# A change to a kernel

A Trainium2 kernel in raw Bass for eight cores. Each change is traced through the code before it is run; then its result is given, and at the end why.

## The inputs

From the reference program:

~~~python
D_MODEL = 1024
BATCH = 1
SEQ = 512
DEPTH = 1
NORM_EPS = 1e-6
RW_HEADS = 8
RW_HEAD_DIM = 64
RW_WIDTH = RW_HEADS * RW_HEAD_DIM
DECAY_LORA = 64
AAA_LORA = 64
GATE_LORA = 160
RW_GN_EPS = 64e-5
RW_SHIFT_WIDTH = 3 * RW_WIDTH + DECAY_LORA + AAA_LORA + GATE_LORA
MLA_HEADS = 8
QK_NOPE = 64
QK_ROPE = 32
V_DIM = 64
Q_LORA = 384
KV_LORA = 256
ROPE_BASE = 10000.0
Q_BLOCK = 128
ATTN_SCALE = 1.0 / math.sqrt(QK_NOPE + QK_ROPE)
IN_WIDTH = RW_SHIFT_WIDTH + Q_LORA + KV_LORA + QK_ROPE + 2 * D_MODEL
PEER_HEADS = 8
N_KEYS = 128
N_EXPERTS = N_KEYS * N_KEYS
PEER_TOPK = 16
D_QUERY = 256
TOKEN_BLOCK = 128
kernel_name = "hybrid_rwkv7_mla_peer_block"
~~~

The reference program's inputs, by name, type and shape, before any split over the cores:

~~~text
x: float32 [1, 512, 1024]
positions: int32 [1, 512]
norm1_w: float32 [1024]
w_in: float32 [1024, 4544]
rw_mu: float32 [1824]
rw_w0: float32 [512]
rw_w2: float32 [64, 512]
rw_a0: float32 [512]
rw_a2: float32 [64, 512]
rw_g2: float32 [160, 512]
rw_k_k: float32 [512]
rw_k_a: float32 [512]
rw_r_k: float32 [8, 64]
rw_ln_w: float32 [512]
rw_ln_b: float32 [512]
rw_w_o: float32 [512, 1024]
mla_q_norm_w: float32 [384]
mla_w_uq: float32 [384, 768]
mla_kv_norm_w: float32 [256]
mla_w_ukv: float32 [256, 1024]
mla_qn_nope_w: float32 [64]
mla_qn_pe_w: float32 [32]
mla_kn_nope_w: float32 [64]
mla_kn_pe_w: float32 [32]
mla_w_o: float32 [512, 1024]
w_out: float32 [1024, 1024]
norm2_w: float32 [1024]
peer_w_query: float32 [1024, 2048]
peer_sub_keys: float32 [8, 2, 128, 128]
peer_u: float32 [16384, 1024]
peer_v: float32 [16384, 1024]
~~~

## The kernel

This version passes the check below. Parts that the changes do not touch are left out, as marked.

~~~python
from contextlib import ExitStack
import numpy as np
import concourse.bass as bass
from concourse import mybir
F32 = mybir.dt.float32
F16 = mybir.dt.float16
I32 = mybir.dt.int32
U32 = mybir.dt.uint32
ALU = mybir.AluOpType
ACT = mybir.ActivationFunctionType
AX = mybir.AxisListType
NCORES = 8
P = 128
T = 512
D = 1024
KT = D // P
EPS = 1e-6
RW = 512
RT = RW // P
C = 64
NCH = T // C
NPR = NCH * RT
HALF = [slice(0, 64), slice(64, 128)]
GN_EPS = 64e-5
Q_LORA, KV_LORA, ROPE = 384, 256, 32
QT, KVT = Q_LORA // P, KV_LORA // P
HEADS, NOPE, QK = 8, 64, 96
PAIRS = HEADS // 2
TT = T // P
PH, NK, TOPK = 8, 128, 16
# ... lines 31 to 33 left out
WHOLE = PICKS - SPLIT
# ... lines 35 to 43 stand in the diff
        ("qn_pe_w", ROPE, 1), ("kn_pe_w", ROPE, 1), ("inv_freq", P, 1)]
VEC_AT = {name: sum(t for _, _, t in VECS[:n]) for n, (name, _, _) in enumerate(VECS)}
NV = sum(t for _, _, t in VECS)
LEVELS = [1, 2, 4, 8, 16, 32]
# ... lines 48 to 51 left out
CONST_AT = {name: (sum(c for _, c in CONSTS[:n]), cols) for n, (name, cols) in enumerate(CONSTS)}
# ... lines 53 to 56 left out
        at, cols = CONST_AT[name]
# ... lines 58 to 63 left out
    half = ROPE // 2
# ... lines 65 to 81 left out
def in_order(names):
    return {name: n + 1 for n, name in enumerate(names.split())}
def chained(eng, sem):
    n = [0]
    def link(ins):
        n[0] += 1
        ins.then_inc(sem, 1)
        eng.wait_ge(sem, n[0])
# ... lines 90 to 96 left out
def phase_trunk(nc, k, io):
    ps, own, small = k.ps, OWN, k.small
    fold, ident, ones, head_ones = map(k.const, ("fold_twice", "ident", "ones", "head_ones"))
    fold = fold[:, 0:C]
    head_rows, row_heads, QUARTER = head_ones[:, 48:80], k.const("row_heads"), [slice(32 * n, 32 * n + 32) for n in range(4)]
    rope = slice(0, ROPE)
    LAST = NCH - 1
    NRAW, NPART = 3, 3
# ... lines 105 to 107 left out
    raw, rstd_rows, diff, wa, xw = k.view(80, [T + 1]), k.view(82.25, [T]), k.view(86, [T]), k.view(88, [T]), k.view(122, [KT, T])
    x, xn, sq, total = k.view(90, [KT, T]), k.view(106, [KT, T]), k.view(146.25, [KT, T]), k.view(162.25, [2, T])
    pos, turns, red, ang = k.view(166.25, [P], I32), k.view(166.75, [P]), k.view(167.25, [P]), k.view(167.75, [P])
    folded = [k.view(168.25 + n / 2, [P]) for n in range(2)]
    g2a, g2b = k.view(194.25, [RW]), k.view(38, [RW])
    w2a2, narrow_w = k.view(26, [RW]), {"kpe": k.view(28, [KT, ROPE]), "gd1": k.view(31, [KT, ROPE])}
    sg, rk = k.view(25, [2, C]), k.view(24, [RT, C])
    mu_part, own_part = small[:, 8:23], small[:, 48:63]
# ... lines 116 to 122 stand in the diff
    GR = 4
    GP = NPR // GR
    AakT, Kt = ([k.view(base + 2 * s, [GP, C]) for s in range(2)] for base in (64, 80))
    Vt = [k.view(88, [GP, C]), k.view(38, [GP, C])]
    ArkT, ArbT, Vt_last = k.view(20, [RT, C]), k.view(24, [RT, C]), k.view(50, [RT, C])
# ... lines 128 to 133 stand in the diff
    down_sq, k_sq = k.view(122, [KVT, T]), [k.view(kb, [T]) for kb in (26, 194.25, 38, 144)]
    k_rows = k_sq[0]
    w_ukv, w_uqn, w_uqp = k.view(72, [KVT, 2 * HEADS * NOPE]), k.view(80, [QT, HEADS * NOPE]), k.view(86, [QT, HEADS * ROPE])
    qn, qn_sq, qn_sd, q_bd, qpe = (k.view(64 + kb, shape) for kb, shape in ((0, [PAIRS, C]), (1, [PAIRS, C]), (2, [PAIRS, C]), (3, [PAIRS, P]), (5, [HEADS, C])))
    q_down_sq, q_down_rstd = k.view(128, [QT, C]), k.view(25.5, [C])
    qpe_sq, qpe_sd, turned = (k.view(kb, [HEADS, C]) for kb in (142, 88, 48))
    kpe_sq, kpe_turned = k.view(126, [T]), k.view(144, [T])
# ... lines 141 to 150 left out
    NT, NB = len(TILES), 3
    T_AT = {name: n for n, name in enumerate(TILES)}
    tile_dst = {"wa": wa, "kpe": kpe, "gd0": sg[:, 0], "gd1": sg[:, 1]}
    tile_mu = {"wa": 12, "gd0": 13, "gd1": 14}
# ... lines 155 to 164 left out
    shifted = [name for name in TILES if name in tile_mu]
    S_AT = {name: n for n, name in enumerate(shifted)}
    NPL = len(PLAIN)
# ... lines 168 to 174 left out
    scale = float(1.0 / np.sqrt(QK))
    RATE = float(np.exp(-0.5))
    def level_mask(name, rows, n):
        m = k.const(name)[rows]
        return m.unsqueeze(1).to_broadcast([m.shape[0], n, C])
    def group(x, g):
        return x[:, g * GP:(g + 1) * GP]
    def bank(n, rows=slice(0, P), cols=GP * C):
        return ps[rows, n, 0:cols].rearrange("p (n t) -> p n t", t=C)
    def unit_part(first_bank, half, part_):
        return ps[:, first_bank + half].rearrange("p (n x t) -> p n x t", x=2, t=C)[:, :, part_]
# ... lines 186 to 189 left out
    def sides(x, g, half):
        at_ = g * GP + half * (GP // 2)
        return x[:, at_:at_ + GP // 2]
# ... lines 193 to 200 left out
    def own_view(n, at_=0):
        return ps[:, n, at_:at_ + RT * C].rearrange("p (j t) -> p j t", t=C)
    NX, LAG = (len(LEVELS) - 2) * GR, 2
    with nc.Block() as block:
        S = lambda names: map(k.sem, names.split())
        x_ld, w_ld, gate_ld, w_out_ld = ([k.sem(f"{name}{s}") for s in range(n)] for name, n in (
            ("x_ld", KT // 2), ("w_ld", NRAW), ("gate_ld", KT), ("w_out_ld", KT // 2)))
        small_ld, vec_ld, lora_ld, ukv_ld, up_ld, mask_ld, w_b_ld, w_a_ld = S(
            "small_ld vec_ld lora_ld ukv_ld up_ld mask_ld w_b_ld w_a_ld")
# ... lines 210 to 217 stand in the diff
        L_ready, ea_ready, ex_in, ex_ready, neg_ready, chain, pool_chain, ang_ready, rope_ready = S(
            "L_ready ea_ready ex_in ex_ready neg_ready chain pool_chain ang_ready rope_ready")
        kk_ready, am_ready, kp_ready, at_ready, kn_ready, decay_ready, bt_ready, kt_ready, fold_ready, q_zero, rk_ready, rk_done, rt_own_ready = S(
            "kk_ready am_ready kp_ready at_ready kn_ready decay_ready bt_ready kt_ready fold_ready q_zero rk_ready rk_done rt_own_ready")
        kK_done, V_done, bB_done, RV_done, KV_done, own_pairs_done = S(
# ... lines 223 to 230 stand in the diff
            "k_done k_out k_ss_done k_inv_done k_ready v_done v_out")
        kpe_folded, kpe_out, k_rows_ready = S("kpe_folded kpe_out k_rows_ready")
# ... lines 233 to 240 stand in the diff
        @block.sync
        def _(sp):
            def x_load(n):
                sp.dma_start(x[:, n], io["xT"][n * P:(n + 1) * P, :]).then_inc(x_ld[n // 2], 16)
            def w_load(n):
                sp.dma_start(ring[n % NRAW], io["w_in"][n]).then_inc(w_ld[n % NRAW], 16)
# ... lines 247 to 249 left out
            for n in range(2, KT):
# ... lines 251 to 256 stand in the diff
                    if old in PLAIN:
                        sp.wait_ge(tile_done, T_AT[old] + 1)
# ... lines 259 to 327 left out
        def _(pe):
# ... lines 329 to 357 left out
            def project_plain(n, steps):
                for f in steps:
                    if n == 0:
                        pe.wait_ge(xw_ready, f + 1)
                    if f == 0:
                        pe.wait_ge(w_ld[n % NRAW], 16)
                    last = pe.matmul(ps[:, bank_of(TILES[n])], ring[n % NRAW][:, f], xw[:, f], start=f == 0, stop=f == KT - 1)
                if f == KT - 1:
                    last.then_inc(tile_done, 1)
# ... lines 367 to 374 left out
            for t in range(TT):
# ... lines 376 to 383 stand in the diff
                        pe.matmul(ps[:, 4, t:t + 1], down_sq[:, f, t * P:(t + 1) * P], ones[:, 0:1], start=f == 0, stop=f == KVT - 1)
                for t in range(TT):
                    pe.matmul(ps[:, 4, TT + t:TT + t + 1], kpe_sq[rope, t * P:(t + 1) * P], ones[rope, 0:1], start=True, stop=True)
                for f in range(QT):
                    last = pe.matmul(ps[:, 4, C:2 * C], ones, q_down_sq[:, f], start=f == 0, stop=f == QT - 1)
                last.then_inc(mla_pe, 1)
            def kv_columns():
# ... lines 391 to 403 left out
            def lora_pairs(first):
                for j in (first, first + 1):
                    cols = slice(j * P, (j + 1) * P)
                    pe.matmul(ps[:, 4 + j % 2], w2a2[0:64, cols], wa[0:64], start=True, stop=True).then_inc(z_done, 1)
                    pe.matmul(ps[:, 6 + j % 2], w2a2[64:128, cols], wa[64:128], start=True, stop=True).then_inc(za_done, 1)
            for n, name in enumerate(TILES):
# ... lines 410 to 412 left out
                if name == "k2":
                    pe.wait_ge(lora_ld, 96)
# ... lines 415 to 445 stand in the diff
            pe.matmul(ps[:, 2, 0:RT * C], head_ones, rk.rearrange("p j t -> p (j t)"), start=True, stop=True).then_inc(rk_done, 1)
            def products(bank_, stationary, moving, n, s_at, m_at):
                for q in range(n):
                    for e in range(2):
                        last = pe.matmul(ps[HALF[e], bank_, q * C:(q + 1) * C], stationary[HALF[e], s_at + q], moving[HALF[e], m_at + q], start=True, stop=True)
                return last
            def crossed_products(bank_, stationary, moving, n=GP, s_at=0, from_home=False):
                for q in range(n):
                    for e in range(2):
                        o = crossed(q, e)
                        rows, out = (HALF[e], HALF[o]) if from_home else (HALF[o], HALF[e])
# ... lines 457 to 473 left out
            pe.wait_ge(rt_own_ready, 1)
# ... lines 475 to 481 stand in the diff
            for g in range(GR):
                for side, first_bank, done_ in ((kt, 0, kK_done), (None, 4, V_done), (bt, 2, bB_done)):
# ... lines 484 to 493 left out
                    else:
# ... lines 495 to 502 stand in the diff
                            for e in range(2):
# ... lines 504 to 509 stand in the diff
                    pe.wait_ge(RV_out, g)
                else:
                    pe.wait_ge(mla_act, MLA_ACT["qd_sd"])
                crossed_products(4, AakT[g % 2], Vt[g % 2]).then_inc(RV_done, 1)
                pe.wait_ge(K_out, 2 * g + 2)
# ... lines 515 to 521 stand in the diff
                    pe.wait_ge(Vt_out, GR)
# ... lines 523 to 561 left out
            def qpe_swap():
                pe.wait_ge(mla_dve, MLA_DVE["qpe_normed"])
                pe.wait_ge(mla_act, MLA_ACT["qpe_sd"])
                pe.matmul(ps[rope, 7], k.const("rope_swap")[rope], qpe[rope].rearrange("p h t -> p (h t)"), start=True, stop=True).then_inc(mla_pe, 1)
# ... lines 566 to 572 stand in the diff
# ... lines 573 to 594 left out
# ... lines 595 to 601 stand in the diff
# ... lines 602 to 604 left out
            def second_product(m):
                g = m % GR
# ... lines 607 to 613 stand in the diff
                    pe.wait_ge(t_out, GR + m)
# ... lines 615 to 660 left out
            def values(j):
                pe.wait_ge(pt_out, j + 1)
# ... lines 663 to 669 stand in the diff
                        last = pe.matmul(ps[HALF[e], 3, 0:C], V[:, t, h * C:(h + 1) * C], probsT[:, j % 2, t, HALF[e]], start=t == 0, stop=t == TT - 1)
# ... lines 671 to 677 stand in the diff
# ... lines 678 to 744 left out
        def _(act):
            def split_hi(n):
                if n >= NT:
                    return
                name = TILES[n]
                if name in NARROW:
                    act.wait_ge(lora_ld, 96)
                else:
                    s = streamed.index(name)
                    act.wait_ge(w_ld[s % NRAW], 16 * (s // NRAW + 1))
                if n >= NPL + NPART:
                    act.wait_ge(tile_done, n - NPART + 1)
                act.activation(w_hi[:, part_of(name), :, 0:tile_m(name)], tile_raw(name), ACT.Copy, scale=SCALE).then_inc(w_hi_ready, 1)
# ... lines 758 to 767 left out
            for n in range(NPL, NPL + NPART - 1):
                split_hi(n)
# ... lines 770 to 775 stand in the diff
                for j in (first, first + 1):
                    act.wait_ge(z_done, j + 1)
                    act.activation(lw[:, j], ps[:, 4 + j % 2], ACT.Sigmoid, bias=k.vec("rw_w0", j)).then_inc(sw_ready, 1)
                for j in (first, first + 1):
                    act.wait_ge(za_done, j + 1)
# ... lines 781 to 795 stand in the diff
                if name == "r1":
# ... lines 797 to 802 left out
                if name == "r2":
                    act.activation(ex[:, :], ex[:, :], ACT.Exp, scale=-RATE).then_inc(ex_ready, 1)
                    act.wait_ge(kk2_done, 1)
                    act.activation(kk_rows, ps[:, 4], ACT.Sqrt).then_inc(norm_ready, 1)
# ... lines 807 to 829 stand in the diff
                split_hi(n + NPART - 1)
                act.wait_ge(tile_done, n + 1)
                out, m = ps[0:tile_m(name), bank_of(name)], tile_m(name)
                if name not in shifted:
                    if name == "kpe":
                        act.activation(kpe_parts, ps[:, bank_of(name)], ACT.Copy).then_inc(out_ready, 1)
                    else:
                        act.activation(tile_dst[name][0:m], out[:, 1:C + 1] if is_own(name) else out, ACT.Copy, scale=1 / SCALE).then_inc(out_ready, 1)
                else:
                    if T_AT[name] == NPL:
                        act.wait_ge(mu_ready, 1)
# ... lines 841 to 850 stand in the diff
                    act.wait_ge(KV_done, g - 1)
                act.activation(by_parity(Vt[g % 2]), two_banks(6), ACT.Copy).then_inc(Vt_out, 1)
                for first_bank, dst, at_, done_, theirs, ours in ((0, Kt[g % 2], 0, kK_done, ak_out, K_out), (2, Bt, g, bB_done, ab_out, B_out)):
# ... lines 854 to 859 left out
                    for half in (1, 0):
# ... lines 861 to 866 stand in the diff
                    act.activation(Vt_last[:, ::2], Vt[g % 2][:, GP - RT::2], ACT.Copy)
# ... lines 868 to 895 left out
            for n in range(NX + GR + LAG):
                if n < NX + GR:
                    act.wait_ge(x_done, n + 1)
# ... lines 899 to 904 stand in the diff
# ... lines 905 to 934 left out
            act.activation(mixedT[:, 2:4], ps[:, 0, 0:2 * P].rearrange("p (i c) -> p i c", c=P), ACT.Copy).then_inc(tail_act, 1)
# ... lines 936 to 947 stand in the diff
                    dve.wait_ge(w_hi_ready, n - NPL + 1)
                    dve.scalar_tensor_tensor(w_lo[:, part_of(name), :, 0:m], tile_raw(name), SCALE, w_hi[:, part_of(name), :, 0:m],
                                             ALU.mult, ALU.subtract).then_inc(w_lo_ready, 1)
# ... lines 951 to 968 left out
            dve.reciprocal(small[:, 0:4], small[:, 4:8]).then_inc(rinv_ready, 1)
# ... lines 970 to 977 stand in the diff
                    dve.tensor_tensor(x_lo[:, n - 1], xn[:, n - 1], x_hi[:, n - 1], ALU.subtract).then_inc(lo_ready, 1)
# ... lines 979 to 1027 stand in the diff
                    for j in range(RT):
                        dve.scalar_tensor_tensor(rk[:, j], k.r[:, j], k.vec("rw_r_k", j), kp_own[:, j], ALU.mult, ALU.mult).then_inc(rk_ready, 1)
# ... lines 1030 to 1037 left out
            def token_shift(name):
                m, dst = tile_m(name), tile_dst[name]
                mu = mu_part[0:m, tile_mu[name]:tile_mu[name] + 1]
                dve.wait_ge(out_ready, T_AT[name] - NPL + 1)
# ... lines 1042 to 1047 stand in the diff
                plain_shift(name)
# ... lines 1049 to 1055 stand in the diff
            dve.wait_ge(rk_done, 1)
            dve.wait_ge(mix_done, len(shifted))
            dve.tensor_tensor(k.bonus[:, :, :], own_view(2), v[:, :, own], ALU.mult)
            dve.wait_ge(out_ready, NT - NPL)
            dve.wait_ge(own_pairs_done, 1)
            dve.tensor_tensor(ArkT, bank(5, cols=RT * C), level_mask("upto", slice(0, P), RT), ALU.mult).then_inc(ark_out, 1)
# ... lines 1062 to 1069 stand in the diff
                    dve.wait_ge(RV_done, g - 1)
                for half in range(2):
                    if half:
# ... lines 1073 to 1105 stand in the diff
                    link(dve.tensor_tensor(kpe[rope], kpe[rope], k.cos[rope], ALU.mult))
                    dve.tensor_tensor(kpe[rope], kpe[rope], kpe_turned[rope], ALU.add).then_inc(mla_dve, 1)
# ... lines 1108 to 1135 left out
            for n in range(NX + GR + LAG):
                m = n - LAG
                g = m % GR
                if m >= 0:
                    dve.wait_ge(t_done, m + 1)
# ... lines 1141 to 1149 stand in the diff
                if j == 0:
# ... lines 1151 to 1223 left out
            dve.tensor_tensor(k.h, ps[:, 3], k.x_own, ALU.add)
# ... lines 1225 to 1230 stand in the diff
            for t, quarter in enumerate((0.0, 0.25)):
                table = folded[t]
# ... lines 1233 to 1249 left out
            pool.wait_ge(tile_done, NT)
# ... lines 1251 to 1262 stand in the diff
    h_sq, hw, hwT, hn = k.view(88, [T]), k.view(16, [T]), k.view(18, [RT, P]), k.view(38, [T])
# ... lines 1264 to 1276 left out
    rows = early + [k.view(kb, [2 * D]) for kb in (106, 122, 90, 162.25, 114, 146.25, 130, 186.25, 170.25)]
    NROWS = len(rows)
    ps = k.ps
# ... lines 1280 to 1285 left out
        q_done, q_out, qT_done, qT_out, sc_done, sc_out, rep_done, rep_out = map(
            k.sem, ("q_done", "q_out", "qT_done", "qT_out", "sc_done", "sc_out", "rep_done", "rep_out"))
# ... lines 1288 to 1497 left out
    half = ROPE // 2
# ... lines 1499 to 1504 left out
    for name, rows, tiles in VECS:
# ... lines 1506 to 1520 left out
    for group, start, tiles in (("r", 0, RT), ("k", RW, RT), ("v", 2 * RW, RT), ("q", q_at, QT), ("kv", kv_at, KVT)):
# ... lines 1522 to 1552 left out
        k.small = ctx.enter_context(nc.sbuf_tensor("small", [P, 68], F32))
        k.eps = ctx.enter_context(nc.sbuf_tensor("eps", [P, 2], F32))
        k.chunk_decay = ctx.enter_context(nc.sbuf_tensor("chunk_decay", [P, RT, NCH], F32))
        k.ps = ctx.enter_context(nc.psum_tensor("ps", [P, 8, 512], F32))
        def view(at_kb, shape, dtype=F32):
            words = int(np.prod(shape)) * mybir.dt.size(dtype) // 4
            at = int(at_kb * 256)
            a = arena[:, at:at + words]
            if dtype != F32:
                a = a.bitcast(dtype)
            if len(shape) > 1:
                names = "abcd"[:len(shape)]
                a = a.rearrange(f"p ({' '.join(names)}) -> p {' '.join(names)}", **dict(zip(names[1:], shape[1:])))
            return a
        k.view = view
        k.arena = arena
        k.r, k.g, k.bonus = (view(20 + n, [RT, C]) for n in range(3))
        k.qd, k.rt = view(23, [QT, C]), view(29, [RT, C])
        k.x_own, k.h, k.norm2_rows = view(30, [T]), view(20, [T]), view(42, [T])
        k.kvd, k.kpe, k.key, k.v = view(32, [KVT, T]), view(36, [T]), view(40, [RT, T]), view(48, [RT, T])
        k.sin, k.cos = view(196.25, [T]), view(198.25, [T])
# ... lines 1574 to 1577 left out
        def sem(name):
            sems.append(nc.alloc_semaphore(name=f"{k.phase}_{name}"))
            return sems[-1]
        k.sem = sem
        k.vec = lambda name, n=0: k.vecs[:, VEC_AT[name] + n:VEC_AT[name] + n + 1]
# ... lines 1583 to 1604 left out
~~~

## The check

Each version is built for the chip and then run in the instruction-level simulator with its race detector on. The run must end, and the outputs must be finite and agree with the reference within bounds. A version can fail by a data race, a semaphore race, a deadlock, NaN or inf, wrong values, a read of memory that it has not written, or a refusal by the build. The simulator fills memory that was never written with NaN and refuses most reads of bytes that still belong to an earlier tile. The race detector takes semaphore waits and drains, with what follows from them, as order. Queue order serves between TensorE's matmuls and transposes, except in the row-tile case below; on another engine it does not order a compute instruction's write after an earlier compute instruction's read, whatever the distance. It also counts as data races, when nothing orders them, two engines on one PSUM bank and 32-partition quadrant, reads included; two matmuls from different row tiles of one tiling mode into one bank and quadrant; and two Pool instructions in which different Q7 cores both read or both write the same 16 partitions, the cores being counted from each operand's start partition. A wait on an engine's compute instruction covers its earlier compute instructions. Most reads of SBUF or PSUM bytes last written under another tensor's name are refused, padding included.

## Change 1, to the kernel above

~~~diff
--- before.py
+++ after.py
@@ -35,9 +35,9 @@
 NE = NK * NK
 OWN = slice(T - C, T)
 SCALE = 256.0
-TILES = "wa k0 k1 gd0 gd1 k2 r0 k3 r1 kv0 r2 kv1 r3 kpe q0 v0 q1 v1 q2 v2 v3".split()
+TILES = "wa k0 k1 gd0 gd1 k2 r0 k3 r1 kv0 r2 kv1 r3 v0 kpe v1 q0 v2 q1 v3 q2".split()
 NARROW = ["kpe", "gd1"]
-PLAIN = ["wa", "k0"]
+PLAIN = ["wa", "k0", "k1"]
 VECS = [("norm1_w", P, 8), ("rw_mu", P, 14), ("rw_mu_tail", 32, 1), ("rw_w0", P, 4), ("rw_a0", P, 4),
         ("rw_k_k", P, 4), ("rw_k_a", P, 4), ("rw_r_k", P, 4), ("rw_ln_w", P, 4), ("rw_ln_b", P, 4),
         ("mla_q_norm_w", P, 3), ("mla_kv_norm_w", P, 2), ("qn_nope_w", P, 1), ("kn_nope_w", P, 1),
@@ -116,7 +116,7 @@
     kp_own, keep = k.bonus, small[:, 24:28]
     key, v, kvd, kpe, qd = k.key, k.v, k.kvd, k.kpe, k.qd
     lw, L, ex, ea, a, a_neg = (k.view(90 + 8 * n, [RT, T]) for n in range(6))
-    kk, kk2, k_neg = lw, a_neg, a
+    kk, kk2, k_neg, a_neg = lw, a_neg, a, k.view(186.25, [RT, T])
     a_mod, FOLD_KB, AT_KB = k.view(138, [RT, T]), 146, 146.25
     fold_at, at = k.view(FOLD_KB, [C]), k.view(AT_KB, [NPR, C])
     bt, kt = k.view(162.25, [NPR, C]), k.view(178.25, [NPR, C])
@@ -128,6 +128,7 @@
     KV, Bt, RV = k.view(90, [NPR, C]), k.view(114, [NPR, C]), k.view(130, [NPR, C])
     AabT, A_level = k.view(98, [NPR, C]), [k.view(kb, [NPR, C]) for kb in (8, 40, 106, 122, 154.25)]
     Tm, TmT, X = k.view(0, [NPR, C]), k.view(186.25, [NPR, C]), [k.view(138 + 2 * s, [GP, C]) for s in range(2)]
+    Mt = [k.view(kb, [GP // 2, C]) for kb in (28, 54)]
     ST, W, R, SA, tmp = *(k.view(52 + n, [RT, C]) for n in range(4)), k.view(44, [RT, C])
     kk_rows, kpe_parts = k.view(162.25, [T]), k.view(164.25, [T])
     K, V = k.view(162.25, [PAIRS, T]), k.view(170.25, [TT, HEADS * NOPE])
@@ -210,8 +211,8 @@
         k.subk_ld, k.w_q_ld = k.sem("subk_ld"), [k.sem(f"w_q_ld{l}") for l in range(HL)]
         sq_ready, total_ready, ss_done, rt_ready, rinv_ready, rstd_done, xn_ready, hi_ready, lo_ready, lo_pool_ready, own_x_ready = S(
             "sq_ready total_ready ss_done rt_ready rinv_ready rstd_done xn_ready hi_ready lo_ready lo_pool_ready own_x_ready")
-        w_hi_ready, w_lo_ready, tile_done, out_ready, pad_ready, xw_ready, mu_ready, rows_ready, mix_done = S(
-            "w_hi_ready w_lo_ready tile_done out_ready pad_ready xw_ready mu_ready rows_ready mix_done")
+        w_hi_ready, w_lo_ready, tile_done, out_ready, pad_ready, xw_ready, mu_ready, rows_ready, zero_ready, mix_done = S(
+            "w_hi_ready w_lo_ready tile_done out_ready pad_ready xw_ready mu_ready rows_ready zero_ready mix_done")
         sg_ready, g_done, g_out = S("sg_ready g_done g_out")
         tw_ready, z_done, za_done, sw_ready, a_ready, kk2_ready, kk2_done, ss_ready, norm_ready, inv_ready, inv_done = S(
             "tw_ready z_done za_done sw_ready a_ready kk2_ready kk2_done ss_ready norm_ready inv_ready inv_done")
@@ -223,8 +224,8 @@
             "kK_done V_done bB_done RV_done KV_done own_pairs_done")
         ak_out, K_out, Vt_out, ab_out, B_out, RV_out, KV_out, ark_out = S(
             "ak_out K_out Vt_out ab_out B_out RV_out KV_out ark_out")
-        level_ready, t_out, tt_out, x_done, x_out, t_done, vlast_out = S(
-            "level_ready t_out tt_out x_done x_out t_done vlast_out")
+        level_ready, t_out, m_out, tt_out, tf_out, x_done, x_out, t_done, vlast_out = S(
+            "level_ready t_out m_out tt_out tf_out x_done x_out t_done vlast_out")
         r_done, r_out, sa_done, sa_out, s_done, s_out, w_add, gate_done = S(
             "r_done r_out sa_done sa_out s_done s_out w_add gate_done")
         k_done, k_out, k_ss_done, k_inv_done, k_ready, v_done, v_out = S(
@@ -233,8 +234,8 @@
         s_scored, nb_ready, exp_ready, diag_ready, pt_done, pt_out, o_done, o_out = S(
             "s_scored nb_ready exp_ready diag_ready pt_done pt_out o_done o_out")
         mla_pe, MLA_PE = k.sem("mla_pe"), in_order("down_sums kv_columns kpe_columns kpe_swap q_up qpe_up q_sums qpe_sums qpe_swap")
-        mla_act, MLA_ACT = k.sem("mla_act"), in_order("kvd_squares qd_squares kpe_squares kvd_sd kpe_sd qd_sd q_out qpe_out k_sd q_sd qpe_sd")
-        mla_dve, MLA_DVE = k.sem("mla_dve"), in_order("down_inverse kvd0 kvd1 qd0 qd1 qd2 kpe_normed kpe q qpe_normed qpe")
+        mla_act, MLA_ACT = k.sem("mla_act"), in_order("kvd_squares kpe_squares qd_squares kvd_sd kpe_sd qd_sd q_out qpe_out k_sd q_sd qpe_sd")
+        mla_dve, MLA_DVE = k.sem("mla_dve"), in_order("down_inverse qd0 qd1 qd2 kvd0 kvd1 kpe_normed kpe q qpe_normed qpe")
         tail_pe, TAIL_PE = k.sem("tail_pe"), in_order("y_state y mla_out yT rwkv_out mixedT0 mixedT1 h")
         tail_act, TAIL_ACT = k.sem("tail_act"), in_order("y_state gates sd mixedT1")
         tail_dve, TAIL_DVE = k.sem("tail_dve"), in_order("bonus y mean dev squares variance rstd yn mla_part yg mixed0 mixed1 mixedT0")
@@ -251,6 +252,7 @@
                 x_load(n)
             w_load(1)
             sp.dma_start(k.consts[:, :], io["consts"]).then_inc(small_ld, 16)
+            w_load(2)
             for n, name in enumerate(streamed):
                 if n >= NRAW:
                     old = streamed[n - NRAW]
@@ -376,8 +378,9 @@
                 last = columns_of(small[:, t:t + 1], ps[:, 7, t * P:(t + 1) * P])
             last.then_inc(rstd_done, 1)
             project_plain(1, range(2, KT))
+            project_plain(2, range(KT))
             def down_sums():
-                pe.wait_ge(mla_act, MLA_ACT["kpe_squares"])
+                pe.wait_ge(mla_act, MLA_ACT["qd_squares"])
                 pe.wait_ge(kk_ready, RT)
                 for t in range(TT):
                     for f in range(KVT):
@@ -415,31 +418,31 @@
                     pe.wait_ge(tw_ready, 1)
                     pe.wait_ge(mix_done, NPL)
                     lora_pairs(0)
-                if name == "k3":
-                    pe.wait_ge(sw_ready, 2)
-                    pe.wait_ge(a_ready, 2)
-                    lora_pairs(2)
                 if name == "r2":
                     pe.wait_ge(a_ready, RT)
                     pe.wait_ge(kk2_ready, RT)
                     for j in range(RT):
                         last = pe.matmul(ps[QUARTER[j], 4], head_rows, kk2[:, j], start=True, stop=True)
                     last.then_inc(kk2_done, 1)
-                if name == "kpe":
+                if name == "v0":
                     pe.wait_ge(inv_ready, 1)
                     for j in range(RT):
                         pe.matmul(ps[:, 4 + j], row_heads[QUARTER[j]], kk_rows[QUARTER[j]], start=True, stop=True).then_inc(inv_done, 1)
-                if name == "q0":
+                if name == "v1":
                     pe.wait_ge(out_ready, T_AT["kpe"] - NPL + 1)
                     pe.wait_ge(g_out, 1)
                     pe.matmul(ps[rope, 0], k.const("fold_four"), kpe_parts, start=True, stop=True).then_inc(kpe_folded, 1)
                 if name == "r0":
                     pe.wait_ge(sg_ready, 2)
+                    pe.wait_ge(zero_ready, 4)
                     for j in range(RT):
                         cols, out = slice(j * P, (j + 1) * P), ps[:, 0, j * C:(j + 1) * C]
                         pe.matmul(out, g2a[:, cols], sg[:, 0], start=True, stop=False)
-                        last = pe.matmul(out, g2b[0:32, cols], sg[0:32, 1], start=False, stop=True)
+                        last = pe.matmul(out, g2b[:, cols], sg[:, 1], start=False, stop=True)
                     last.then_inc(g_done, 1)
+                    pe.wait_ge(sw_ready, 2)
+                    pe.wait_ge(a_ready, 2)
+                    lora_pairs(2)
             pe.wait_ge(rk_ready, RT)
             pe.wait_ge(mix_done, len(shifted) - 1)
             pe.wait_ge(out_ready, NT - NPL - 1)
@@ -475,7 +478,6 @@
             pe.wait_ge(bt_ready, 1)
             products(5, kt, k.rt, RT, LAST * RT, 0).then_inc(own_pairs_done, 1)
             crossed_products(6, bt, k.rt, RT, LAST * RT, from_home=True).then_inc(own_pairs_done, 1)
-            down_sums()
             pe.wait_ge(kpe_out, 1)
             pe.wait_ge(out_ready, NT - NPL)
             pe.wait_ge(mix_done, len(shifted))
@@ -495,8 +497,8 @@
                         if g:
                             pe.wait_ge(ak_out if side is kt else ab_out, 2 * g)
                             pe.wait_ge(K_out if side is kt else B_out, 2 * g)
-                            if side is bt:
-                                pe.wait_ge(mla_dve, MLA_DVE[("kvd1", "kpe_normed", "kpe")[g - 1]])
+                            if side is bt and g >= 2:
+                                pe.wait_ge(mla_dve, MLA_DVE[("kvd1", "kpe_normed")[g - 2]])
                         elif side is bt:
                             pe.wait_ge(ark_out, 1)
                         for q in range(GP):
@@ -504,6 +506,8 @@
                                 o = crossed(q, e)
                                 last = pe.matmul(ps[HALF[o], first_bank + q % 2, q // 2 * P:(q // 2 + 1) * P], side[HALF[e], g * GP + q], fold_and(g * GP + q)[HALF[e]], start=True, stop=True)
                     last.then_inc(done_, 1)
+                if g == 0:
+                    down_sums()
                 pe.wait_ge(ak_out, 2 * g + 2)
                 pe.wait_ge(Vt_out, g + 1)
                 if g:
@@ -515,7 +519,7 @@
                 crossed_products(6, Kt[g % 2], Vt[g % 2]).then_inc(KV_done, 1)
                 pe.wait_ge(ab_out, 2 * g + 2)
                 pe.wait_ge(B_out, 2 * g + 2)
-                (kv_columns, kpe_columns, kpe_swap, lambda: None)[g]()
+                (lambda: None, kv_columns, kpe_columns, kpe_swap)[g]()
             def k_pair(j):
                 if j == 0:
                     pe.wait_ge(V_done, GR)
@@ -566,7 +570,7 @@
             def v_tile(t):
                 if t == 0:
                     pe.wait_ge(ukv_ld, 16)
-                    pe.wait_ge(mla_dve, MLA_DVE["qd2"])
+                    pe.wait_ge(mla_dve, MLA_DVE["kvd1"])
                     pe.wait_ge(KV_out, GR)
                 elif t == 1:
                     pe.wait_ge(mla_dve, MLA_DVE["kpe"])
@@ -595,7 +599,7 @@
             def first_product(n):
                 level, g = divmod(n, GR)
                 pe.wait_ge(t_out, n + 1)
-                pe.wait_ge(level_ready, g * len(A_level) + level + 1)
+                pe.wait_ge(level_ready, n + 1)
                 if n:
                     pe.wait_ge(x_out, n)
                 else:
@@ -607,7 +611,7 @@
                 pe.wait_ge(x_out, m + 1)
                 pe.wait_ge(tt_out, m + 1)
                 if m >= NX + 2:
-                    pe.wait_ge(tt_out, GR + m - 1)
+                    pe.wait_ge(tf_out, m - NX - 1)
                 elif m > NX:
                     pe.wait_ge(t_out, GR + NX)
                 elif m:
@@ -663,7 +667,7 @@
                 if j:
                     pe.wait_ge(o_out, j)
                 else:
-                    pe.wait_ge(tt_out, NX + 2 * GR)
+                    pe.wait_ge(tf_out, GR)
                 for t in range(TT):
                     for e in range(2):
                         h = 2 * j + e
@@ -671,7 +675,7 @@
                 last.then_inc(o_done, 1)
             pieces = iter(range(2 * KT))
             for c in range(NCH):
-                pe.wait_ge(tt_out, NX + GR + c // 2 + 1)
+                pe.wait_ge(tf_out, c // 2 + 1)
                 if c == 0:
                     pe.wait_ge(x_out, NX + GR)
                 if c:
@@ -770,6 +774,11 @@
             for n in range(KT):
                 act.wait_ge(xn_ready, n + 1)
                 act.activation(x_hi[:, n], xn[:, n], ACT.Copy).then_inc(hi_ready, 1)
+            act.wait_ge(ang_ready, 2)
+            for table, angle in ((k.sin, folded[0]), (k.cos, folded[1])):
+                for t in range(TT):
+                    last = act.activation(table[rope, t * P:(t + 1) * P], angle[QUARTER[t]], ACT.Sin)
+                last.then_inc(rope_ready, 1)
             act.wait_ge(mix_done, 1)
             act.activation(wa[0:64], wa[0:64], ACT.Tanh).then_inc(tw_ready, 1)
             def lora_out(first):
@@ -781,15 +790,15 @@
                     act.activation(a[:, j], ps[:, 6 + j % 2], ACT.Sigmoid, bias=k.vec("rw_a0", j)).then_inc(a_ready, 1)
             def beside(name):
                 if name == "k2":
+                    act.wait_ge(mix_done, S_AT["gd1"] + 1)
+                    act.activation(sg[:, 0], sg[:, 0], ACT.Sigmoid).then_inc(sg_ready, 1)
+                    act.activation(sg[0:32, 1], sg[0:32, 1], ACT.Sigmoid).then_inc(sg_ready, 1)
                     act.wait_ge(lo_ready, KT // 2)
                     act.wait_ge(lo_pool_ready, KT // 2)
                     lora_out(0)
-                if name == "k2":
-                    act.wait_ge(mix_done, S_AT["gd1"] + 1)
-                    act.activation(sg[:, 0], sg[:, 0], ACT.Sigmoid).then_inc(sg_ready, 1)
-                    act.activation(sg[0:32, 1], sg[0:32, 1], ACT.Sigmoid).then_inc(sg_ready, 1)
+                if name == "r0":
+                    lora_out(2)
                 if name == "k3":
-                    lora_out(2)
                     act.wait_ge(mix_done, S_AT["k3"] + 1)
                     for j in range(RT):
                         act.activation(kk2[:, j], key[:, j], ACT.Square, scale=k.vec("rw_k_k", j)).then_inc(kk2_ready, 1)
@@ -807,23 +816,17 @@
                 if name == "r1":
                     act.wait_ge(g_done, 1)
                     act.activation(k.g[:, :, :], own_view(0), ACT.Copy).then_inc(g_out, 1)
-                if name == "v1":
+                if name == "q1":
                     act.wait_ge(kt_ready, 1)
-                    act.wait_ge(bt_ready, 1)
                     act.activation(down_sq[:, :], kvd[:, :], ACT.Square).then_inc(mla_act, 1)
+                    act.wait_ge(kpe_out, 1)
+                    act.activation(kpe_sq[rope], kpe[rope], ACT.Square).then_inc(mla_act, 1)
                 if name == "q2":
                     act.wait_ge(out_ready, T_AT["q2"] - NPL + 1)
                     act.activation(q_down_sq[:, :], qd[:, :], ACT.Square).then_inc(mla_act, 1)
-                    act.activation(kpe_sq[rope], kpe[rope], ACT.Square).then_inc(mla_act, 1)
-                if name == "q0":
+                if name == "v1":
                     act.wait_ge(kpe_folded, 1)
                     act.activation(kpe[rope], ps[rope, 0], ACT.Copy, scale=1 / SCALE).then_inc(kpe_out, 1)
-                if name == "r3":
-                    act.wait_ge(ang_ready, 2)
-                    for table, angle in ((k.sin, folded[0]), (k.cos, folded[1])):
-                        for t in range(TT):
-                            last = act.activation(table[rope, t * P:(t + 1) * P], angle[QUARTER[t]], ACT.Sin)
-                        last.then_inc(rope_ready, 1)
             for n, name in enumerate(TILES):
                 if name in PLAIN:
                     continue
@@ -841,10 +844,17 @@
                     now = out[:, 1:C + 1] if is_own(name) else out
                     act.activation(tile_dst[name][0:m], now, ACT.Copy, scale=own_part[0:m, tile_mu[name]:tile_mu[name] + 1]).then_inc(out_ready, 1)
                 beside(name)
-            act.wait_ge(mla_pe, MLA_PE["down_sums"])
-            act.activation(small[:, 40:44], ps[:, 4, 0:TT], ACT.Sqrt, scale=1.0 / KV_LORA, bias=k.eps[:, 0:1]).then_inc(mla_act, 1)
-            act.activation(small[:, 44:48], ps[:, 4, TT:2 * TT], ACT.Sqrt, scale=1.0 / ROPE, bias=k.eps[:, 0:1]).then_inc(mla_act, 1)
-            act.activation(q_down_rstd, ps[:, 4, C:2 * C], ACT.Sqrt, scale=1.0 / Q_LORA, bias=k.eps[:, 0:1]).then_inc(mla_act, 1)
+            act.activation(small[:, 32:33], k.eps[:, 0:1], ACT.Sqrt)
+            def down_deviations():
+                act.wait_ge(mla_pe, MLA_PE["down_sums"])
+                act.activation(small[:, 40:44], ps[:, 4, 0:TT], ACT.Sqrt, scale=1.0 / KV_LORA, bias=k.eps[:, 0:1]).then_inc(mla_act, 1)
+                act.activation(small[:, 44:48], ps[:, 4, TT:2 * TT], ACT.Sqrt, scale=1.0 / ROPE, bias=k.eps[:, 0:1]).then_inc(mla_act, 1)
+                act.activation(q_down_rstd, ps[:, 4, C:2 * C], ACT.Sqrt, scale=1.0 / Q_LORA, bias=k.eps[:, 0:1]).then_inc(mla_act, 1)
+            def side_home(src, g, count):
+                act.wait_ge(m_out, count)
+                for e in range(2):
+                    last = act.activation(sides(TmT, g, 1)[HALF[e]], src[HALF[1 - e]], ACT.Copy)
+                last.then_inc(tt_out, 1)
             for g in range(GR):
                 act.wait_ge(V_done, g + 1)
                 if g >= 2:
@@ -861,6 +871,9 @@
                         if half == 0:
                             act.wait_ge(theirs, 2 * g + 1)
                         act.activation(half_group(dst, at_, half), unit_part(first_bank, half, 0), ACT.Copy).then_inc(ours, 1)
+                if g == 0:
+                    down_deviations()
+                side_home(Mt[0], g, g + 1)
                 act.wait_ge(KV_done, g + 1)
                 act.activation(by_parity(group(KV, g)), two_banks(6), ACT.Copy).then_inc(KV_out, 1)
                 if g == GR - 1:
@@ -899,6 +912,9 @@
                     if n >= 2:
                         act.wait_ge(t_done, n - 1)
                     act.activation(in_sides(X[n % 2], 0), two_banks(0), ACT.Copy).then_inc(x_out, 1)
+                if 0 <= n - LAG - 1 < NX:
+                    m = n - LAG - 1
+                    side_home(Mt[m % 2], m % GR, GR + m + 1)
                 beside_inverse(n)
             def exponent(j):
                 act.wait_ge(nb_ready, j + 1)
@@ -936,12 +952,10 @@
         @block.vector
         def _(dve):
             link = chained(dve, chain)
-            def turned_over(dst, src, g):
+            def turned_over(dst, src):
                 flat = lambda x: x.rearrange("p n t -> p (n t)")
-                dve.transpose(flat(sides(dst, g, 0)), flat(sides(src, g, 0)))
-                for e in range(2):
-                    last = dve.transpose(flat(sides(dst, g, 1)[HALF[e]]), flat(sides(src, g, 1)[HALF[1 - e]]))
-                return last
+                dve.transpose(flat(dst[0]), flat(src[0]))
+                return dve.transpose(flat(dst[1]), flat(src[1]))
             def split_lo(n):
                 if n < NT:
                     name, m = TILES[n], tile_m(TILES[n])
@@ -970,8 +984,8 @@
             dve.wait_ge(rstd_done, 1)
             dve.wait_ge(xw_ready, KT)
             for n in range(KT):
-                if n in (2, 5):
-                    split_lo(NPL + n // 3)
+                if n in (4, 6):
+                    split_lo(NPL + n // 2 - 2)
                 dve.tensor_tensor(xn[:, n], xw[:, n], ps[:, 7], ALU.mult).then_inc(xn_ready, 1)
                 if n % 2:
                     dve.wait_ge(hi_ready, n)
@@ -979,49 +993,51 @@
             def chunks(x_):
                 return x_.rearrange("p (c t) -> p c t", t=C)
             def beside(name):
-                if name == "k3":
+                if name == "r0":
                     dve.wait_ge(own_x_ready, 1)
                     for j in range(RT):
                         dve.wait_ge(sw_ready, j + 1)
                         dve.tensor_tensor_scan(L[:, j], k.const("chunk_start"), lw[:, j], 0.0,
                                                ALU.mult, ALU.add).then_inc(L_ready, 1)
+                if name == "k3":
                     dve.wait_ge(L_ready, RT)
                     dve.tensor_tensor(ex[:, :], L[:, :], lw[:, :], ALU.subtract).then_inc(ex_in, 1)
-                if name == "k3":
                     k_a = k.vecs[:, VEC_AT["rw_k_a"]:VEC_AT["rw_k_a"] + RT]
                     link(dve.tensor_scalar(keep, k_a, -1.0, 1.0, ALU.mult, ALU.add))
                     dve.wait_ge(a_ready, RT)
                     for j in range(RT):
                         dve.tensor_scalar(a_mod[:, j], a[:, j], k.vec("rw_k_a", j), keep[:, j:j + 1], ALU.mult, ALU.add).then_inc(am_ready, 1)
-                if name == "r2":
+                if name == "kv0":
                     dve.wait_ge(am_ready, RT)
                     dve.tensor_tensor(kp_own[:, :], key[:, :, own], a_mod[:, :, own], ALU.mult).then_inc(kp_ready, 1)
+                if name == "r2":
                     dve.wait_ge(neg_ready, 1)
-                    dve.wait_ge(kk2_done, 1)
                     link(dve.tensor_tensor(a_neg[:, :], a[:, :], L[:, :], ALU.mult))
+                if name == "kv1":
                     dve.wait_ge(norm_ready, 1)
                     link(dve.tensor_scalar(kk_rows, kk_rows, 1e-12, None, ALU.max))
                     dve.reciprocal(kk_rows, kk_rows).then_inc(inv_ready, 1)
-                if name == "kpe":
+                if name == "v0":
                     dve.wait_ge(ex_in, 1)
                     for j in range(RT):
                         dve.wait_ge(inv_done, j + 1)
                         dve.scalar_tensor_tensor(kk[:, j], key[:, j], k.vec("rw_k_k", j), ps[:, 4 + j], ALU.mult, ALU.mult).then_inc(kk_ready, 1)
-                if name == "v0":
+                if name == "v1":
                     dve.wait_ge(kk_ready, RT)
                     dve.wait_ge(ex_ready, 1)
                     for j in range(RT):
                         dve.scalar_tensor_tensor(at.rearrange("p (c j) t -> p c j t", j=RT)[:, :, j], chunks(kk[:, j]), -1.0, chunks(ex[:, j]),
                                                  ALU.mult, ALU.mult).then_inc(at_ready, 1)
-                if name == "v1":
+                if name == "v2":
                     dve.wait_ge(rope_ready, 2)
                     dve.tensor_tensor(by_unit(bt), by_chunk(kk), by_chunk(a_neg), ALU.mult).then_inc(bt_ready, 1)
-                if name == "q1":
+                if name == "q0":
                     dve.wait_ge(kn_ready, 1)
                     dve.tensor_tensor(by_unit(kt), by_chunk(key), by_chunk(k_neg), ALU.mult).then_inc(kt_ready, 1)
+                if name == "q1":
                     dve.wait_ge(ea_ready, 1)
                     dve.tensor_copy(k.chunk_decay[:, :, :], ea.rearrange("p j (c t) -> p j c t", t=C)[:, :, :, C - 1]).then_inc(decay_ready, 1)
-                if name == "q0":
+                if name == "kpe":
                     dve.wait_ge(kp_ready, 1)
                     dve.tensor_tensor(k_neg[:, :], a_mod[:, :], L[:, :], ALU.mult).then_inc(kn_ready, 1)
                     dve.wait_ge(mix_done, S_AT["r3"] + 1)
@@ -1042,6 +1058,7 @@
                 n, first = (C, 0) if is_own(name) else (T - 1, 1)
                 dst = dst[0:m, first:first + n]
                 dve.scalar_tensor_tensor(dst, ps[0:m, bank_of(name), 0:n], mu, dst, ALU.mult, ALU.add).then_inc(mix_done, 1)
+            split_lo(NPL + 2)
             dve.tensor_copy(rstd_rows, ps[:, 7]).then_inc(rows_ready, 1)
             dve.wait_ge(rows_ready, 1)
             for name in PLAIN:
@@ -1049,7 +1066,8 @@
             for n, name in enumerate(TILES):
                 if name in PLAIN:
                     continue
-                split_lo(n + NPART - 1)
+                if n > NPL:
+                    split_lo(n + NPART - 1)
                 if name in shifted:
                     token_shift(name)
                 beside(name)
@@ -1062,8 +1080,6 @@
             dve.wait_ge(own_pairs_done, 2)
             upto = k.const("upto").unsqueeze(1).unsqueeze(1).to_broadcast([P, 2, RT // 2, C])
             dve.tensor_tensor(by_parity(ArbT), two_banks(6, RT), upto, ALU.mult).then_inc(ark_out, 1)
-            dve.wait_ge(mla_act, MLA_ACT["kpe_sd"])
-            dve.reciprocal(small[:, 40:48], small[:, 40:48]).then_inc(mla_dve, 1)
             for g in range(GR):
                 dve.wait_ge(kK_done, g + 1)
                 if g >= 2:
@@ -1073,33 +1089,40 @@
                         dve.wait_ge(K_out, 2 * g + 1)
                     dve.tensor_tensor(half_group(AakT[g % 2], 0, half), unit_part(0, half, 1), level_mask("strict", slice(0, P), GP // 2), ALU.mult).then_inc(ak_out, 1)
                 dve.wait_ge(bB_done, g + 1)
+                if g:
+                    dve.wait_ge(tt_out, g)
+                    dve.wait_ge(t_out, g)
                 for half in range(2):
                     if half:
                         dve.wait_ge(B_out, 2 * g + 1)
+                    level1 = level_mask("level1_t", slice(0, P), GP // 2)
+                    if half == 0:
+                        dve.tensor_tensor(sides(TmT, g, 0), unit_part(2, half, 1), level1, ALU.mult)
+                    else:
+                        dve.tensor_tensor(Mt[0], unit_part(2, half, 1), level1, ALU.mult)
                     dve.tensor_tensor(sides(AabT, g, half), unit_part(2, half, 1), level_mask("strict", slice(0, P), GP // 2), ALU.mult).then_inc(ab_out, 1)
                 dve.wait_ge(ab_out, 2 * g + 2)
-                link(dve.tensor_tensor(group(Tm, g), group(AabT, g), level_mask("level1_t", slice(0, P), GP), ALU.mult))
                 identity = fold.unsqueeze(1).to_broadcast([P, GP // 2, C])
-                dve.tensor_tensor(sides(TmT, g, 0), sides(Tm, g, 0), identity, ALU.add)
-                for e in range(2):
-                    last = dve.tensor_tensor(sides(TmT, g, 1)[HALF[e]], sides(Tm, g, 1)[HALF[1 - e]], identity[HALF[1 - e]], ALU.add)
-                last.then_inc(tt_out, 1)
-                dve.wait_ge(tt_out, g + 1)
-                turned_over(Tm, TmT, g).then_inc(t_out, 1)
+                dve.tensor_tensor(sides(TmT, g, 0), sides(TmT, g, 0), identity, ALU.add)
+                dve.tensor_tensor(Mt[0], Mt[0], identity, ALU.add).then_inc(m_out, 1)
+                dve.wait_ge(m_out, g + 1)
+                turned_over((sides(Tm, g, 0), sides(Tm, g, 1)), (sides(TmT, g, 0), Mt[0])).then_inc(t_out, 1)
                 dve.wait_ge(RV_done, g + 1)
                 dve.tensor_copy(by_parity(group(RV, g)), two_banks(4)).then_inc(RV_out, 1)
                 if g == 0:
                     dve.wait_ge(mla_act, MLA_ACT["qd_sd"])
+                    dve.reciprocal(small[:, 40:48], small[:, 40:48]).then_inc(mla_dve, 1)
                     link(dve.reciprocal(q_down_rstd, q_down_rstd))
+                    for f in range(QT):
+                        dve.scalar_tensor_tensor(qd[:, f], qd[:, f], k.vec("mla_q_norm_w", f), q_down_rstd, ALU.mult, ALU.mult).then_inc(mla_dve, 1)
+                if g == 1:
                     dve.wait_ge(mla_pe, MLA_PE["kv_columns"])
                     for f in range(KVT):
                         dve.scalar_tensor_tensor(kvd[:, f], kvd[:, f], k.vec("mla_kv_norm_w", f), ps[:, 2], ALU.mult, ALU.mult).then_inc(mla_dve, 1)
-                    for f in range(QT):
-                        dve.scalar_tensor_tensor(qd[:, f], qd[:, f], k.vec("mla_q_norm_w", f), q_down_rstd, ALU.mult, ALU.mult).then_inc(mla_dve, 1)
-                if g == 1:
+                if g == 2:
                     dve.wait_ge(mla_pe, MLA_PE["kpe_columns"])
                     dve.scalar_tensor_tensor(kpe[rope], kpe[rope], k.vec("kn_pe_w")[rope], ps[rope, 2], ALU.mult, ALU.mult).then_inc(mla_dve, 1)
-                if g == GR - 2:
+                if g == GR - 1:
                     dve.wait_ge(mla_pe, MLA_PE["kpe_swap"])
                     dve.wait_ge(rope_ready, 2)
                     link(dve.tensor_tensor(kpe_turned[rope], ps[rope, 2], k.sin[rope], ALU.mult))
@@ -1141,9 +1164,12 @@
                 if 0 <= m < NX:
                     dve.tensor_tensor(in_sides(Tm, g), two_banks(2), in_sides(Tm, g), ALU.add).then_inc(t_out, 1)
                     dve.wait_ge(t_out, GR + m + 1)
-                    turned_over(TmT, Tm, g).then_inc(tt_out, 1)
+                    if m >= 2:
+                        dve.wait_ge(tt_out, GR + m - 1)
+                    turned_over((sides(TmT, g, 0), Mt[m % 2]), (sides(Tm, g, 0), sides(Tm, g, 1))).then_inc(m_out, 1)
                 if m >= NX:
-                    dve.tensor_tensor(group(TmT, g), bank(2 + m % 2), group(TmT, g), ALU.add).then_inc(tt_out, 1)
+                    dve.wait_ge(tt_out, m + 1)
+                    dve.tensor_tensor(group(TmT, g), bank(2 + m % 2), group(TmT, g), ALU.add).then_inc(tf_out, 1)
                 beside_inverse(n)
             def top(j):
                 dve.wait_ge(s_scored, j + 1)
@@ -1225,6 +1251,10 @@
         @block.gpsimd
         def _(pool):
             link = chained(pool, pool_chain)
+            for rows in (slice(32, 64), HALF[1]):
+                pool.memset(g2b[rows], 0.0).then_inc(zero_ready, 1)
+                pool.memset(sg[rows, 1], 0.0).then_inc(zero_ready, 1)
+            pool.wait_ge(zero_ready, 4)
             pool.wait_ge(vec_ld, 16 * (1 + TT))
             link(pool.tensor_copy(ang, pos))
             link(pool.tensor_scalar(ang, ang, k.vec("inv_freq"), None, ALU.mult))
@@ -1251,12 +1281,14 @@
             pool.wait_ge(at_ready, RT)
             pool.wait_ge(kt_ready, 1)
             pool.wait_ge(mla_pe, MLA_PE["down_sums"])
-            for g in range(GR):
-                pool.wait_ge(ab_out, 2 * g + 2)
-                for level, dst in zip(LEVELS[1:], A_level):
+            for level, dst in zip(LEVELS[1:], A_level):
+                for g in range(GR):
+                    if dst is A_level[0]:
+                        pool.wait_ge(m_out, g + 1)
                     pool.tensor_tensor(group(dst, g), group(AabT, g), level_mask(f"level{level}_t", slice(0, P), GP), ALU.mult).then_inc(level_ready, 1)
-            pool.wait_ge(RV_done, GR)
-            pool.memset(q_bd[:, :], 0.0).then_inc(q_zero, 1)
+                if dst is A_level[0]:
+                    pool.wait_ge(RV_done, GR)
+                    pool.memset(q_bd[:, :], 0.0).then_inc(q_zero, 1)
             pool.wait_ge(q_zero, 1)
 def phase_peer(nc, k, io):
     h = k.h
~~~

### Trace

1. The diff in order:
- TILES tail reordered; PLAIN gains k1, so NPL goes 2 to 3.
- `a_neg` moves to 186.25 KB; kk2 keeps the old place at 130. New `Mt` at 28 and 54 KB.
- New semaphores zero_ready, m_out, tf_out. mla_act and mla_dve orders change.
- SP adds `w_load(2)`.
- PE adds `project_plain(2, range(KT))`, moves hooks (lora_pairs(2) to r0, inverse to v0, fold to v1), widens the g2b matmul to 128 rows, and moves down_sums into g == 0. kv_columns and the others go one group later, and tf_out replaces late tt_out waits.
- ACT moves the Sin block ahead of Tanh, reorders `beside`, adds down_deviations and side_home.
- DVE rewrites turned_over, moves split_lo calls, spreads `beside`, and builds TmT and Mt from PSUM.
- Pool adds four memsets and puts levels outermost.

2. Are the new Mt slots free? GP = 8, so [4, 64] fp32 is 1 KB: 28–29 and 54–55. The first held the kpe weights, used only in the projections. The second lies in v (48–56) and in R. Mt[1] is first written at m = 1, after the V products, and R comes after the `tf_out` waits. Free.

3. Is a_neg at 186.25 (8 KB, to 194.25) clear of g2a and kt? kt ends at 186.25 and g2a starts at 194.25. TmT shares the place. PE waits `bt_ready` before own_pairs_done, and DVE waits own_pairs_done before the first TmT write, so the read of a_neg is ordered before it. Lines that place x_hi, x_lo and the ring are left out; nothing printed contradicts the placement.

4. Counts in the inverse, with NX = 16 and GR = 4. m_out is g + 1 in the groups, then GR+m+1 (5..20). tt_out comes from ACT: 1..4, then 5..20. For m = 0, PE waits tt_out 1; for m = 16, DVE waits tt_out 17, which is the side_home of m = 12 for the same group. tf_out runs 1..4; second_product(18) waits tf_out 1, the evacuation of bank 2 by m = 16. ACT trip n waits the m_out of m = n−3, made in DVE trip n−1. These counts close.

5. Group phase: is Mt[0] reused too soon? For g > 0, DVE waits `tt_out, g` (ACT's read) and `t_out, g` (its own transpose read). The in-place add reads TmT and Mt after `ab_out, 2 * g + 2`, which follows both products. ACT takes bank half 1 first and DVE half 0, and the first ab_out of the trip follows both DVE reads of that bank. No conflict.

6. Pool: `level_ready` now counts level * 4 + g + 1 = n + 1, as PE waits. The memsets at rows 32–63 and 64–127 touch disjoint partitions, `pool.wait_ge(zero_ready, 4)` precedes full-height work, and PE waits the same 4. Whether the g2b DMA stays in rows 0–31 is in left-out lines; the old use `g2b[0:32]` agrees with that.

7. `w_load(2)`: does the loop load index 2 again? The deciding line is left out. Nothing is concluded from it.

8. Start-up splits. ACT's prologue is `for n in range(NPL, NPL + NPART - 1): split_hi(n)`. With NPL = 3 and NPART = 3 that is n = 3 and 4, so w_hi_ready reaches 2. Next come the KT copies to x_hi, then the Sin block behind `ang_ready, 2`, then `act.wait_ge(mix_done, 1)` and Tanh. Only after that does the TILES loop begin, whose first trip (n = 3) calls `split_hi(n + NPART - 1)` = split_hi(5). That gives w_hi_ready 3.

9. DVE side. In the KT loop, n = 4 calls split_lo(3 + 0) and n = 6 calls split_lo(3 + 1), waiting w_hi_ready 1 and 2. Both are met by the prologue. Then, before the plain tiles, the change adds `split_lo(NPL + 2)` = split_lo(5). Its guard is `if n < NT`, true for 5 < 21. It then executes `dve.wait_ge(w_hi_ready, n - NPL + 1)`, that is w_hi_ready >= 3.

10. Can w_hi_ready reach 3 before that wait? The third increment is in ACT's loop, behind `mix_done, 1`. Who increments mix_done first? The shift ends in `.then_inc(mix_done, 1)` on DVE, and `for name in PLAIN: plain_shift(name)` stands after the added split_lo(5) in the DVE stream. PE's `pe.wait_ge(mix_done, NPL)` confirms that the plain shifts are what make the first three counts.

11. Could another path break the circle? The ACT prologue and the xn/Sin/Tanh stretch are printed contiguously, with no third split_hi between. The old code called split_lo(NPL + 2) inside the tile loop, after `plain_shift`. There mix_done had already risen, so ACT could go on. The `if n > NPL` guard on DVE only skips the duplicate call. ACT's queue is FIFO and the sequencer stops at its wait, so split_hi(5) cannot overtake it.

12. The cycle: DVE holds at w_hi_ready >= 3 with the value 2; ACT holds at mix_done >= 1 with the value 0. The Sin block ahead of it needs only Pool's angles and adds no escape. PE finishes the plain tiles and likely later stalls at tw_ready. Every schedule reaches this, long before the inverse or the group code.

13. Weighing: the buffer moves, the new semaphores and the Pool reordering hold in the printed lines. The early split_lo closes a circular wait between VectorE and ScalarE near the start, certain on any timing. The forecast is a deadlock.

Verdict before the run: it deadlocks (chance of passing: 4 in 100).

### Result

The version deadlocked.

~~~text
DeadlockException: Deadlock detected!
simulate(): machine quiescent with 44 timeline(s) still parked — deadlock:
  core 0 I-2491: parked on SemWait { wait: SyncWait { sync_type: semaphore, id: 153, ant_name: Some("trunk_mix_done"), wait_mode: sem_ge_imm, wait_value: Some(1), wait_reg: None }, receive_overhead_ns: 8 }
  core 0 I-285: parked on SemWait { wait: SyncWait { sync_type: semaphore, id: 145, ant_name: Some("trunk_w_lo_ready"), wait_mode: sem_ge_imm, wait_value: Some(3), wait_reg: None }, receive_overhead_ns: 29 }
  core 0 I-2942: parked on SemWait { wait: SyncWait { sync_type: semaphore, id: 144, ant_name: Some("trunk_w_hi_ready"), wait_mode: sem_ge_imm, wait_value: Some(3), wait_reg: None }, receive_overhead_ns: 7 }
[cut]
~~~

## Trying a fix

Steps 9 to 12 found this circle: DVE's added `split_lo(NPL + 2)` is the wait for `w_hi_ready` 3, while ACT holds at `mix_done` 1. PE's `w_lo_ready` 3 is its consequence. The repair lets the plain shifts precede that call.

~~~diff
--- before.py
+++ after.py
@@ -1059,9 +1059,9 @@
                 dst = dst[0:m, first:first + n]
                 dve.scalar_tensor_tensor(dst, ps[0:m, bank_of(name), 0:n], mu, dst, ALU.mult, ALU.add).then_inc(mix_done, 1)
-            split_lo(NPL + 2)
             dve.tensor_copy(rstd_rows, ps[:, 7]).then_inc(rows_ready, 1)
             dve.wait_ge(rows_ready, 1)
             for name in PLAIN:
                 plain_shift(name)
+            split_lo(NPL + 2)
             for n, name in enumerate(TILES):
                 if name in PLAIN:
~~~

The shift of wa raises `mix_done` to 1 without `w_hi_ready` 3, so ACT passes Tanh, reaches `split_hi(5)` and releases DVE, then PE. The call still runs once, because the guard `n > NPL` stays, so the counts of `w_lo_ready` are unchanged. The patch adds no new overlap. What remains is the rest of a large change, never reached by the first run: left-out ring loads and buffer places could still hide a race. Chance of passing: 62 in 100.

The patched version failed with a data race.

~~~text
PsumBankConflict: PSUM bank conflict (core 0): PE WRITE(ps) and the earlier DVE READ(ps) both use PSUM bank 2, partitions 0-31, and nothing orders them: the earlier instruction is DVE instruction #104 and engine PE is only synchronized with DVE instructions through #102. Two engines may not access one 2048-byte PSUM bank within the same 32-partition quadrant at the same time, reads included and whether or not their bytes overlap (here partitions 0-127 on DVE and 0-127 on PE): the bank is one single-ported RAM per partition and the hardware does not arbitrate. On trn2 the NEFF runs to completion and NRT reports TRAINIUM_NC_ERROR_TYPE_PSUM_COLLISION (NRT_EXEC_COMPLETED_WITH_ERR, code 1004), a colliding read can return corrupted data and a colliding Activation or DVE write is mostly dropped; measured for every pairing of a PE write, an Activation read or write and a DVE read or write in one block, clean across quadrants and across banks. Order the two with a semaphore wait, or put them on different banks. (neuron-cc's scheduler fences such pairs, in a pass concourse does not run; Tile s
~~~

### A second try, on top of the first

The first fault is gone: the run passes the start-up, and a race that the deadlock hid now shows. PE writes PSUM bank 2 with only DVE #102 ordered before it, while DVE #104 reads that bank. The rk product, `pe.matmul(ps[:, 2, 0:RT * C], head_ones, ...)`, waits for `mix_done` at `len(shifted) - 1`. In the old TILES v3 stood last, and that count left out only its shift. Change 1 puts q2 last and v3 at index 19, likely on bank 2, since `bank_of` is left out. Counting in DVE's stream agrees: `split_lo(20)` in the trip of q1, the `chunk_decay` copy, then the v3 shift, three consecutive instructions. PE knows the first through `w_lo_ready`. The repair covers v3's shift too, so the count becomes `len(shifted)`.

~~~diff
--- before.py
+++ after.py
@@ -445,5 +445,5 @@
                     lora_pairs(2)
             pe.wait_ge(rk_ready, RT)
-            pe.wait_ge(mix_done, len(shifted) - 1)
+            pe.wait_ge(mix_done, len(shifted))
             pe.wait_ge(out_ready, NT - NPL - 1)
             pe.matmul(ps[:, 2, 0:RT * C], head_ones, rk.rearrange("p j t -> p (j t)"), start=True, stop=True).then_inc(rk_done, 1)
~~~

The full count comes from the v3 shift, so the rk product follows DVE's last shift. No circle arises: that shift needs only ACT's copy of v3, which precedes this product, and DVE waits for `rk_done` later. `out_ready` at `NT - NPL - 1` still leaves out only q2, which was on another bank if the banks cycle. The risk is another stale wait further on, such as bank 2 after the later `kpe_swap`, where several lines are left out. Chance of passing: 66 in 100.

The patched version passed the check.

Both faults are gone from the check; the patched version was not run on a chip. The patches cure them: PE's added wait is for a read of the bank it writes, and DVE's split again follows the plain shifts. That gives up the early split of tile 5; an ACT-side `split_hi(5)` ahead of its `mix_done` wait, with its call in the tile loop skipped, might keep it. The first message names no engine for the wait on `w_lo_ready` 3: that it is PE's was guessed, and so was PE's wait that covers DVE #102. That DVE #104 is the shift of v3, on bank 2, was inferred too, since `bank_of` is left out; the passing run agrees with it.

## Why change 1 failed

Two rules decide the case, both seen in the code and the runs. Each queue stops at its own wait, so an increment placed behind a wait cannot serve work that the wait itself needs. Before the change the split of tile `NPL + 2` ran in DVE's tile loop, after the plain shifts.

The second rule concerns the race: a wait count written as "all but the last" holds, for a PSUM write, only while the item it leaves out is on another bank or quadrant, or otherwise ordered. In the old TILES the last item was v3, whose shift could be left out. A PE write and a DVE read of one PSUM bank and quadrant need a semaphore order, even with disjoint bytes; the Trainium skill's page on PSUM states that the hardware does not arbitrate them.

A chip would hang on the circular wait as well (not run); the Trainium skill's page on debugging hangs lists unsatisfiable waits as a cause.

The trace in hindsight. The forecast was right and by the true cause; steps 8 to 10 decided it.

Step 12 has one side remark that is wrong: PE "later stalls at tw_ready". The shown part of the message prints no such wait; PE stops before it, at `w_lo_ready` 3, though the lines that tell this are left out. The cycle does not depend on it.

Step 10 rests partly on left-out lines: the quoted `.then_inc(mix_done, 1)` stands in token_shift, while plain_shift's body is not printed. Both run after split_lo(5), so the order holds.

Step 1 names the reordered TILES tail, but no step asks which waits leave out the last tile. That is where the race lay, behind the deadlock.

Step 7 left `w_load(2)` open; the patched version keeps it, which settles that doubt for the check. It also keeps the Mt slots, a_neg's place and the inverse counts of steps 2 to 4.

To carry over. When a change moves a consumer's wait earlier in one engine's stream, find the increment that supplies the exact count and check every wait ahead of it on the producer, since one of them may need work that now follows the moved wait. When a list is reordered, recheck every count that stands for a position in it, such as its length less one.
